# A change to a kernel

A Trainium2 kernel in Tile. Each change is traced through the code before it is run; then its result is given, and at the end why.

## The inputs

From the reference program:

~~~python
D_MODEL = 1024
BATCH = 1
SEQ = 256
DEPTH = 1
CTX_LEN = 256
GRID_W = 64
EXPAND = 2
D_INNER = EXPAND * D_MODEL
D_FOURIER = D_INNER // 4
FOURIER_GROUP = 64
N_FOURIER_GROUPS = D_FOURIER // FOURIER_GROUP
D_SSD = D_INNER - D_FOURIER
SSD_HEAD_DIM = 64
N_SSD_HEADS = D_SSD // SSD_HEAD_DIM
N_BC_GROUPS = 4
HEADS_PER_GROUP = N_SSD_HEADS // N_BC_GROUPS
D_STATE = 128
CONV_K = 3
CONV_CH = D_SSD + 2 * N_BC_GROUPS * D_STATE
CHUNK = 128
D_PROJ = 2 * D_FOURIER + D_SSD + CONV_CH + 2 * N_SSD_HEADS
PROJ_SPLITS = (D_FOURIER, 2 * D_FOURIER, 2 * D_FOURIER + D_SSD, 2 * D_FOURIER + D_SSD + CONV_CH)
EPS = 1e-6
DEPTH_2 = 2
ATTN_BLOCK = 128
ROPE_BASE = 10000.0
RMS_EPS = 1e-6
DIFF_HEADS = 4
DIFF_HEAD_DIM = 64
NA_HEADS = 8
NA_HEAD_DIM = 64
NA_WIN_ROWS_MAX = 8
NA_WIN_COLS = 16
MLA_HEADS = 8
MLA_Q_RANK = 256
MLA_KV_RANK = 128
MLA_NOPE_DIM = 64
MLA_ROPE_DIM = 32
MLA_V_DIM = 64
RET_HEADS = 4
RET_QK_DIM = 64
RET_V_DIM = 128
RET_CHUNK = 128
N_EXPERTS = 16
def setup_inputs(seed=0):
    out = dict(first_inputs(seed))
    for name, value in second_inputs(seed + 1).items():
        if name != "x":
            out[name + "_2"] = value
    return out
def setup_inputs(seed=0):
    import zlib
    import numpy as np
    out = dict(_drawn_inputs(seed))
    spreads = {}
    factors = {'ctx': 7.348,
     'c_ctx': 8.0,
     'norm_w': 2.762,
     'conv_b': 5.532,
     'd_skip': 4.593,
     'ssd_norm_w': 3.82,
     'b_fourier': 8.0,
     'ada_b_2': 3.713,
     'norm_mix_2': 8.0,
     'norm_ffn_2': 7.07,
     'final_norm_2': 2.709,
     'diff_lambda_2': 4.645,
     'diff_subln_2': 8.0,
     'na_rpb_2': 8.0,
     'mla_q_norm_2': 8.0,
     'mla_kv_norm_2': 8.0}
    for name, (base, spread) in spreads.items():
        noise = np.random.default_rng([zlib.crc32(name.encode()), seed]).standard_normal(out[name].shape)
        drawn = base * np.exp(spread * noise) if base else spread * noise
        out[name] = jnp.asarray(drawn.astype(out[name].dtype))
    for name, factor in factors.items():
        out[name] = (out[name] * factor).astype(out[name].dtype)
    return out
~~~

## The kernel

This version passes the check below. Parts that the changes do not touch are left out, as marked.

~~~python
import math
from contextlib import ExitStack
import numpy as np
import concourse.bass as bass
import concourse.tile as tile
from concourse import mybir
from concourse._compat import with_exitstack
import concourse._compat as _compat
def _quiet(msg, *args, **kwargs):
    pass
_compat.warn_once_per_call_stack = _quiet
_compat.log.warn_once_per_call_stack = _quiet
try:
    import concourse.bass as _b
    _b.log.warn_once_per_call_stack = _quiet
except Exception:
    pass
F32 = mybir.dt.float32
F32R = mybir.dt.float32r
AF = mybir.ActivationFunctionType
OP = mybir.AluOpType
AX = mybir.AxisListType
PSUM = bass.MemoryType.PSUM
EPS = 1e-6
NRING = 4
NHI = 4
def _constants():
# ... lines 28 to 32 left out
    iota1 = np.tile(np.arange(1, 33, dtype=f), (128, 1))
# ... lines 34 to 77 left out
    even = np.concatenate([np.tile(c64, (2, 1)), np.tile(s64, (2, 1)), perm, na.reshape(128, 128), flip], 1)
# ... lines 79 to 95 left out
def kernel_body(ctx, tc, A, out, dbg=None):
    nc = tc.nc
    dbg = dbg or {}
    V, S, G, PE = nc.vector, nc.scalar, nc.gpsimd, nc.tensor
    def enter(stack=None, **kw):
        return (stack or ctx).enter_context(tc.tile_pool(**kw))
# ... lines 102 to 106 left out
    PS = {"turn": 0, "stack": ExitStack()}
    def banks(**n):
        PS["stack"].close()
        PS["stack"] = ExitStack()
        PS["turn"] += 1
        PS["pool"] = enter(PS["stack"], name=f"ps{PS['turn']}", bufs=1, space=PSUM, reuse_waits="tile")
        PS["n"] = n
    def ps_(tag):
        return PS["pool"].tile([128, 512], F32, name="ps_" + tag, tag=tag, bufs=PS["n"][tag])
    def psa():
        return ps_("a")
    def psb():
        return ps_("b")
    banks(a=4, b=4)
    def mm(o, l, r, start=True, stop=True, **kw):
        PE.matmul(o, l, r, start=start, stop=stop, **kw)
    flip_eng = [0]
    def evac(o, i):
        flip_eng[0] ^= 1
        if flip_eng[0]:
            S.activation(o, i, AF.Copy)
        else:
            V.tensor_copy(o, i)
    def affine(o, i, scale, shift):
        flip_eng[0] ^= 1
        if flip_eng[0]:
            S.activation(o, i, AF.Identity, bias=shift, scale=scale)
        else:
            V.tensor_scalar(o, i, scale, shift, op0=OP.mult, op1=OP.add)
    def scaled(o, i, scale):
        flip_eng[0] ^= 1
        if flip_eng[0]:
            S.activation(o, i, AF.Copy, scale=scale)
        else:
            V.tensor_scalar(o, i, scale, None, op0=OP.mult)
    def dump(name, ap):
        if name in dbg:
            S.dma_start(dbg[name], ap)
    def bcast(ap, shape):
        return ap.to_broadcast(shape)
    def load_w(src, parts, k0=0, k=8):
        n = sum(m for _, m in parts)
        w = ring.tile([128, 2048], F32, name="w", tag="w")
        wv = w[:, :k * n].rearrange("p (k n) -> p k n", k=k)
        sv = src.rearrange("(k p) n -> p k n", p=128)[:, k0:k0 + k]
        o = 0
        for c0, m in parts:
            nc.sync.dma_start(wv[:, :, o:o + m], sv[:, :, c0:c0 + m])
            o += m
        return wv
    flip_lo = [0]
    hi_tags = ["wi", "wh"]
    def split(wv):
        k, n = wv.shape[1], wv.shape[2]
        hi_tags.append(hi_tags.pop(0))
        t = hring.tile([128, 2, 1024], F32R, name="wh", tag=hi_tags[0])
        hv, lo = (t[:, i, :k * n].rearrange("p (k n) -> p k n", k=k) for i in range(2))
        S.activation(hv, wv, AF.Copy)
        flip_lo[0] = (flip_lo[0] + 1) % 3
        (G if flip_lo[0] == 0 else V).tensor_tensor(lo, wv, hv, op=OP.subtract)
        return hv, lo
    def mm3(o, l, r, start, stop):
        mm(o, l[0], r[0], start, False)
        mm(o, l[0], r[1], False, False)
        mm(o, l[1], r[0], False, stop)
    ALL = slice(None)
    def cut(pair, *idx):
        return [t[idx] for t in pair]
    def products(wv, outs, first=True, last=True):
        k, n = wv.shape[1], wv.shape[2]
        kh = max(1, min(k, 1024 // n))
        for k0 in range(0, k, kh):
            k1 = min(k, k0 + kh)
            part = split(wv[:, k0:k1])
            for o, f in outs:
                for i in range(k0, k1):
                    l, r = f(i, cut(part, ALL, i - k0))
                    mm3(o, l, r, first and i == 0, last and i == k - 1)
            yield
    def now(gen):
        for _ in gen:
            pass
    def as_rows(yT, c0, n, k0=0):
        return lambda k, w: (cut(w, ALL, slice(c0, c0 + 128)), cut(yT, ALL, k0 + k, n if isinstance(n, slice) else slice(0, n)))
    def as_cols(yT, t, k0=0, c=ALL):
        return lambda k, w: (cut(yT, ALL, k0 + k, slice(128 * t, 128 * t + 128)), cut(w, ALL, c))
    kb = pers.tile([128, 672], F32, name="kb")
    ident = kb[:, 0:128]
    tri = kb[:, 128:640].rearrange("p (a b) -> p a b", a=4)
    iota1 = kb[:, 640:672]
    ones = pers.tile([128, 128], F32, name="ones")
    misc = pers.tile([128, 5], F32, name="misc")
    mhalf = misc[:, 0:1]
    def tr(o, i):
        n = i.shape[0]
        PE.transpose(o, i, ident[:n, :n])
    def tr_at(o, i):
        n = i.shape[0]
        mm(o, i, ident[:n, :n])
    VC = pers.tile([128, 96], F32, name="VC")
    BC = pers.tile([128, 120], F32, name="BC")
    SC = pers.tile([128, 8, 2, 32], F32, name="SC")
    x = pers.tile([128, 2, 1024], F32, name="x")
    M1 = pers.tile([128, 24, 2], F32, name="M1")
    M2 = [pers.tile([128, 48, 2], F32, name=f"M2_{l}") for l in range(2)]
    MS = pers.tile([128, 5, 8, 2], F32, name="MS")
    def tokens(ap):
        return ap.rearrange("o (t p) d -> p (o t) d", p=128)
    hts = ExitStack()
    htp = enter(hts, name="hTp", bufs=1, side="right", reuse_waits="tile")
    hT = [htp.tile([128, 8, 512], F32R, name=f"hT{i}") for i in range(2)]
    CV = htp.tile([128, 200], F32, name="CV")
    pro = ExitStack()
    pp = enter(pro, name="pro", bufs=1, reuse_waits="tile")
    cx = pp.tile([128, 2, 1024], F32, name="cx")
    v1 = pp.tile([128, 128], F32, name="v1")
    v2 = pp.tile([128, 2, 128], F32, name="v2")
    v4 = pp.tile([128, 128], F32, name="v4")
    v5 = pp.tile([24, 256], F32, name="v5")
    def rows_in(t, r0, ap, eng=G):
        n = ap.shape[0]
        eng.dma_start(t[r0:r0 + n, :], ap)
        return r0 + n
    def conditions(i, names, engs):
        v = pp.tile([16, 128], F32, name=f"v0{i}")
# ... lines 232 to 256 left out
    VCI = {"norm_w": 0}
# ... lines 258 to 290 left out
    def vcol(name, i):
        c = VCI[name] + i
        return VC[:, c:c + 1]
    early = {}
    def ada_early(l, s, slots):
        src = A["ada_w_2"][l].rearrange("(k p) n -> p k n", p=128)
        early[l, s] = []
        for b in range(2):
            pool, tag = slots[b]
            w = pool.tile([128, 2048], F32, name="wm", tag=tag).rearrange("p (k n) -> p k n", k=4)
            nc.sync.dma_start(w, src[:, 4 * b:4 * b + 4, 512 * s:512 * s + 512])
            early[l, s].append(w)
    def in_pairs(j, n=128):
        c = 256 * (j // 2) + j % 2
        return slice(c, c + 2 * n - 1, 2)
    def ada(src, s, pair, cols, bias, between=None, bank=None, ws=None):
# ... lines 307 to 317 left out
        r = rowp.tile([128, 512], F32, name="ra", tag="r")
# ... lines 319 to 324 left out
    def ada1(s, bank=None, between=None):
        ada(w_ada, s, 0, M1, BC[:, 0:24], between, bank)
    def ada2(l, s):
        ada(A["ada_w_2"][l], s, 1, M2[l], BC[:, 24 + 48 * l:72 + 48 * l], ws=early.pop((l, s), None))
    def scale_cols(i, sc, name, off, c=slice(0, 8)):
        n = c.stop - c.start
        o = VCI[name] + off + c.start
        V.scalar_tensor_tensor(MS[:, i, c], sc[:, c], 1.0, bcast(VC[:, o:o + n, None], [128, n, 2]),
                               op0=OP.add, op1=OP.mult)
    def diag(col, h):
        t = rowp.tile([128, 512], F32, name="dg", tag="r")
        G.tensor_tensor(t.rearrange("p (a b) -> p a b", a=4), bcast(ident[:, None, :], [128, 4, 128]),
                        bcast(col[:, 4 * h:4 * h + 4, None], [128, 4, 128]), op=OP.mult)
        return t
    def gate_bcast(o, col, h):
        p = psb()
        mm(p, ones, diag(col, h))
        evac(o, p)
    powed = [None]
    def rstd(ss, n, width, q=None):
        m = sm.tile([128, n], F32, name="ms")
        V.tensor_scalar(m, ss, 1.0 / width, EPS, op0=OP.mult, op1=OP.add)
        if q is None:
            q = sm.tile([128, n], F32, name="rs")
        powed[0] = G.tensor_tensor(q, m, bcast(mhalf, [128, n]), op=OP.pow).ins
        return q
    def normed(o, src, junk=None):
        ss = sm.tile([128, 2, 2], F32, name="ss4")
# ... lines 353 to 364 left out
    def mod_T(xn, dst, i, shift, st):
        for kk in range(4):
# ... lines 367 to 371 left out
            t = rowp.tile([128, 512], F32, name="r", tag="r").rearrange("p (j n) -> p j n", j=2)
# ... lines 373 to 384 left out
        V.tensor_scalar(m, z, 0.0, None, op0=OP.max)
        V.tensor_scalar(u, z, 0.0, None, op0=OP.min)
        V.tensor_tensor(u, u, m, op=OP.subtract)
        S.activation(e, u, AF.Exp)
        V.tensor_scalar(u, e, 1.0, None, op0=OP.add)
        S.activation(l, u, AF.Ln)
        V.tensor_scalar(d, u, -1.0, None, op0=OP.add)
        V.tensor_scalar(g, d, 0.0, None, op0=OP.is_equal)
        V.tensor_tensor(d, d, g, op=OP.add)
        V.reciprocal(d, d)
        V.tensor_tensor(l, l, d, op=OP.mult)
        V.tensor_tensor(l, l, g, op=OP.add)
        V.tensor_tensor(l, l, e, op=OP.mult)
        V.tensor_tensor(m, m, l, op=OP.add)
        return m
    xn = pp.tile([128, 2, 1024], F32, name="xn")
    cn = pp.tile([128, 2, 1024], F32, name="cn")
    hf = pp.tile([128, 8, 512], F32, name="hf")
# ... lines 403 to 407 left out
    after = powed[0]
# ... lines 409 to 414 left out
    def mod_half(i):
        scale_cols(0, M1[:, 8:16, :], "norm_w", 0, slice(4 * i, 4 * i + 4))
        for k in range(4 * i, 4 * i + 4):
            t = rowp.tile([128, 512], F32, name="r", tag="r")
            for st in range(2):
                c = slice(256 * st, 256 * st + 256)
                V.tensor_scalar(t[:, c], hf[:, k, c], MS[:, 0, k, st:st + 1], M1[:, k, st:st + 1], op0=OP.mult, op1=OP.add)
            S.activation(hT[0][:, k], t, AF.Copy)
            (G if k % 2 else V).tensor_tensor(hT[1][:, k], t, hT[0][:, k], op=OP.subtract)
    def chan2(parts, n):
        ps = [psa()[:, 0:n] for j in range(2)]
        return ps, products(load_w(w_in, parts),
                            [(ps[j], as_rows(hT, 128 * j, n)) for j in range(2)])
    mod_half(0)
    started = [chan2([(256 * j, 256)], 256) for j in range(1)]
    for ps, g_ in started:
# ... lines 431 to 447 left out
    hp = sp.tile([128, 2, 48], F32, name="hp")
    dsk = sp.tile([128, 24], F32, name="dsk")
    def bc_rows(src, n):
        return bass.AP(tensor=src.tensor, offset=src.offset, ap=[[0, 128], [1, n]])
# ... lines 452 to 454 left out
    trr = sp.tile([128, 2, 128], F32R, name="trr")
    V.tensor_copy(trr, tri[:, 2:4])
    ah = [sp.tile([128, 2, 48], F32R, name=f"ah{i}") for i in range(2)]
    dt = sp.tile([128, 4, 48], F32, name="dt")
    a = sp.tile([128, 4, 48], F32, name="a")
    ea = sp.tile([128, 6, 48], F32, name="ea")
    ws = sp.tile([128, 3, 48], F32, name="ws")
    def time_steps():
# ... lines 463 to 465 left out
        r = rowp.tile([128, 512], F32, name="r", tag="r")
# ... lines 467 to 470 left out
        w7 = fp_.tile([128, 7, 192], F32, name="w7", tag="uc")
# ... lines 472 to 479 left out
    def decay_sums():
        p = psb()
        def asum(c0, mat, tile_i, d, start=True, stop=True):
            mm(p[:, c0 + 24 * d:c0 + 24 * d + 24], mat, a[:, tile_i, 24 * d:24 * d + 24], start=start, stop=stop)
        for c in range(2):
# ... lines 485 to 489 left out
        asum(144, ones, 3, 0, start=False)
# ... lines 491 to 493 left out
        asum(192, ones, 2, 1, start=False)
# ... lines 495 to 500 left out
    def heads(t, g):
        return t.rearrange("p (d g r) -> p d g r", d=2, g=4)[:, :, g, :, None]
    def conv(ps, ch, dst=None):
        acc = wk.tile([128, 512], F32, name="acc", bufs=3)
        has_ctx = dst is None
        n = 512 if has_ctx else 256
        def tap(i, j):
            c = (3 * i + j) * 20 + ch
            return CV[:, c:c + 1]
# ... lines 510 to 531 left out
    def some_ada(n):
        for _ in range(min(n, len(todo))):
            f = todo.pop(0)
            f[0](*f[1:])
    def out_part(yT, k0, nk, first):
        for h in range(2):
            w = load_w(w_out, [(512 * h, 512)], k0=k0, k=nk)
            ps = [psa() for t in range(2)]
            yield from products(w, [(ps[t], as_cols(yT, t)) for t in range(2)])
            for t in range(2):
                d = acc_o[:, t, 512 * h:512 * h + 512]
                if first:
                    evac(d, ps[t])
                else:
                    V.tensor_tensor(d, d, ps[t], op=OP.add)
    fs = ExitStack()
    fp_ = enter(fs, name="b1f", bufs=1, reuse_waits="tile")
    wdt = fp_.tile([128, 8, 48], F32, name="wdt")
    S.dma_start(wdt, w_in.rearrange("(k p) n -> p k n", p=128)[:, :, 5120:5168])
    wdh = fp_.tile([128, 8, 48], F32R, name="wdh")
    S.activation(wdh, wdt, AF.Copy)
    wdl = fp_.tile([128, 8, 48], F32R, name="wdl")
    V.tensor_tensor(wdl, wdt, wdh, op=OP.subtract)
    def fourier():
        kd = fp_.tile([128, 1280], F32, name="kd")
# ... lines 557 to 559 left out
        uT = fp_.tile([128, 4, 256], F32, name="uT")
        zT = fp_.tile([128, 4, 256], F32, name="zT")
# ... lines 562 to 568 left out
        uc = fp_.tile([128, 2, 2, 512], F32, name="uc", tag="uc")
        mT = fp_.tile([128, 4, 256], F32, name="mT")
        xf = [fp_.tile([128, 4, 256], F32R, name=f"xf{i}") for i in range(2)]
# ... lines 572 to 604 left out
    def hd(ap):
        return ap.rearrange("p (r e) -> p r e", e=64)
    def hd2(ap):
        return ap.rearrange("p d (r e) -> p d r e", e=64)
    GA = {}
    def dense_group(g):
        gp = (wa, wb)[g % 2]
        xs = gp.tile([128, 4, 384], F32, name="xs")
        Bt = gp.tile([128, 4, 128], F32, name="Bt")
        bT = gp.tile([128, 256], F32, name="bT")
        cT = gp.tile([128, 256], F32, name="cT")
        zs = gp.tile([128, 2, 384], F32, name="zs")
# ... lines 617 to 631 left out
        ps = psa()[:, 0:256]
        yield from products(load_w(w_in, [(4608 + 128 * g, 128)]), [(ps, as_rows(hT, 0, 256))])
        conv(ps, 16 + g, cT)
        ps = [psa()[:, 0:384] for t in range(2)]
# ... lines 636 to 641 left out
    def decay_group(g):
        for c in range(2):
            parts = []
            for d in range(2):
                hi_tags.append(hi_tags.pop(0))
                t = hring.tile([128, 2, 1024], F32R, name="wh", tag=hi_tags[0])
# ... lines 648 to 664 left out
    def ssd_group(g):
        xs, Bt, bT, cT, zs = GA.pop(g)
        def weighted(src, w):
            t = wk.tile([128, 2, 384], F32, name="w3")
            G.tensor_tensor(hd2(t), src, bcast(w, [128, 2, 6, 64]), op=OP.mult)
            return t
        h0 = GA["wm"].tile([128, 2, 384], F32, name="h0")
        xw = [weighted(bcast(hd(xs[:, 2 + i])[:, None], [128, 2, 6, 64]), heads(ws[:, 1 + i], g)) for i in range(2)]
        cb = GA["wm"].tile([128, 2, 2, 128], F32, name="cb")
        ps = psb()
# ... lines 675 to 679 left out
        def mask(c):
            w = wk.tile([128, 2, 384], F32, name="w3").rearrange("p a (r l) -> p (a r) l", l=128)
            for r in range(6):
                h = 6 * g + r
                S.activation(w[:, r], cb[:, c, 0], AF.Copy, scale=dt[:, c, h:h + 1])
                V.scalar_tensor_tensor(w[:, r], cb[:, c, 1], dt[:, c, 24 + h:25 + h], w[:, r], op0=OP.mult, op1=OP.add)
            V.tensor_tensor(GA["mt"][:, c], GA["mt"][:, c], w, op=OP.mult)
# ... lines 687 to 694 left out
        hs = GA["wm"].tile([128, 2, 384], F32, name="hs")
# ... lines 696 to 703 left out
        gy = GA["wm"].tile([128, 2, 384], F32, name="gy")
        ss = sm.tile([128, 2], F32, name="ssg")
        for c in range(2):
# ... lines 707 to 709 left out
            y = GA["wm"].tile([128, 2, 384], F32, name="y")
# ... lines 711 to 729 left out
        xg = [GA["wm"].tile([128, 3, 256], F32R, name=f"xg{i}") for i in range(2)]
# ... lines 731 to 739 left out
    def out_group(g):
        yield from out_part(GA.pop(g), 4 + 3 * g, 3, False)
    held = [0]
    def weave(main, other=(), rate=1.0, n_ada=0.0):
# ... lines 744 to 756 left out
    def chain(*gens):
        for g_ in gens:
            yield from g_
    def open_wm():
        fs.close()
        GA["wm"] = enter(b1, name="b1m", bufs=1, reuse_waits="tile")
        GA["mt"] = GA["wm"].tile([128, 2, 6, 128], F32, name="mt")
        yield
# ... lines 765 to 769 left out
    c_n = tcp.tile([128, 2, 1024], F32, name="c_n")
    def ctx_norm():
        nc.sync.dma_start(c_n, tokens(A["ctx_2"]))
        yield
        normed(c_n, c_n, psb)
        yield
    for g in range(3):
        prev = [out_group(g - 1)] if g else []
        more = [ctx_norm()] if g == 1 else []
# ... lines 779 to 791 left out
    def pair8(pool, tag):
        return [pool.tile([128, 8, 256], F32R, name=f"{tag}{i}", tag=f"{tag}{i}") for i in range(2)]
    def even_dense(st, eT, KV, Q, rope=None):
        def chan(i, dst, scale, rot):
            for j2 in range(2):
                ps = [psa()[:, 0:256] for j in range(2)]
                yield from products(load_w(e_in, [(512 * i + 256 * j2, 256)]),
                                    [(ps[j], as_rows(eT, 128 * j, 256)) for j in range(2)])
                for j in range(2):
# ... lines 801 to 805 left out
                    if rot:
# ... lines 807 to 809 left out
                        t = rowp.tile([128, 512], F32, name="tmp", tag="r")
# ... lines 811 to 813 left out
        def tok(i, dst):
            for j in range(2):
                ps = [psa()[:, 0:256] for t in range(2)]
                yield from products(load_w(e_in, [(512 * i + 256 * j, 256)]),
                                    [(ps[t], as_cols(eT, t)) for t in range(2)])
                for t in range(2):
                    evac(dst[:, 512 * t + 256 * j:512 * t + 256 * j + 256], ps[t])
# ... lines 821 to 831 left out
    Qc = e1.tile([128, 8, 256], F32, name="Q", tag="q1")
    KVc = e2.tile([128, 4, 1024], F32, name="KV", tag="kv1")
# ... lines 834 to 838 left out
    xr = bo.tile([128, 2, 1024], F32, name="xr")
    S.dma_start(xr, tokens(A["x"]))
    fnw = bo.tile([128, 1024], F32, name="fnw")
    S.dma_start(fnw, bc_rows(A["final_norm_w"], 1024))
    ss = sm.tile([128, 2], F32, name="ss")
    for h in range(2):
        g1t = bo.tile([128, 512], F32, name="g1t", bufs=2)
# ... lines 846 to 856 left out
    def out_proj(pool, yT, src, col, dst, gts=None):
        for h in range(2 if gts is not None else 0):
            gate_bcast(gts[:, h], col, h)
        for h in range(2):
            if gts is None:
                gt = pool.tile([128, 512], F32, name="gt")
                gate_bcast(gt, col, h)
            else:
                gt = gts[:, h]
            ps = [psa() for t in range(2)]
            for b in range(2):
                w = load_w(src, [(512 * h, 512)], k0=4 * b, k=4)
                yield from products(w, [(ps[t], as_cols(yT, t, 4 * b)) for t in range(2)], b == 0, b == 1)
            for t in range(2):
                d = dst[:, t, 512 * h:512 * h + 512]
                tmp = rowp.tile([128, 512], F32, name="tmp", tag="r")
                V.tensor_tensor(tmp, ps[t], gt, op=OP.mult)
                V.tensor_tensor(d, d, tmp, op=OP.add)
    def softmax_p(wp, ps, n, scale, name, npr=3):
        mx = sm.tile([128, 1], F32, name="mx", bufs=6)
        V.reduce_max(mx, ps[:, :n], axis=AX.X)
        nb = sm.tile([128, 1], F32, name="nb", bufs=6)
        V.tensor_scalar(nb, mx, -scale, None, op0=OP.mult)
        pr = wp.tile([128, 512], F32, name=name, tag="pr", bufs=npr)
        su = sm.tile([128, 1], F32, name="su", bufs=6)
        S.activation(pr[:, :n], ps[:, :n], AF.Exp, bias=nb, scale=scale, accum_out=su)
        return pr, su
    def transposed(wp, pr, nk):
        pt = psb()
        for i in range(nk):
            tr(pt[:, 128 * i:128 * i + 128], pr[:, 128 * i:128 * i + 128])
        o = wp.tile([128, 4, 128], F32, name="prT", bufs=2)
        evac(o[:, :nk], pt[:, :128 * nk].rearrange("p (a b) -> p a b", b=128))
        return o
    def to_T(src, dst, cols=None):
        for kk in range(4):
# ... lines 893 to 897 left out
            hi, lo = (d[:, 2 * kk:2 * kk + 2].rearrange("p a b -> p (a b)") for d in dst)
            c = None if cols is None else cols(2 * kk)
            if c is None:
                S.activation(hi, p, AF.Copy)
                V.tensor_tensor(lo, p, hi, op=OP.subtract)
# ... lines 903 to 905 left out
    RWC = tri[:, 0].rearrange("p (k n) -> p k n", k=8)
    AFF = [BC[:, 32 * s:32 * s + 32].rearrange("p (t e) -> p t e", t=2) for s in range(2)]
    RW = [tri[:, 2].rearrange("p (k n) -> p k n", k=8), RWC]
    def router_rows(l):
        nc.sync.dma_start(RW[l].rearrange("p (m i) n -> p m (i n)", i=2), A["moe_router_2"][l].rearrange("(m p i) n -> p m (i n)", p=128, i=2))
    router_rows(0)
    RWS = {}
    POS = [tri[:, 1, 32 * s:32 * s + 32].rearrange("p (t e) -> p t e", t=2) for s in range(2)]
    RSH = [tri[:, 1, 64 + 16 * s:80 + 16 * s] for s in range(2)]
    def router(l, s):
        t = rowp.tile([128, 512], F32, name="rs_", tag="r")
        G.tensor_tensor(t[:, 0:128].rearrange("p (k n) -> p k n", k=8), RW[l],
                        bcast(M2[l][:, 24:32, s, None], [128, 8, 16]), op=OP.mult)
        V.reduce_sum(t[:, 128:144], t[:, 0:128].rearrange("p (k n) -> p n k", k=8), axis=AX.X)
        p = psb()
        mm(p[:, 0:16], ones, t[:, 128:144])
        V.tensor_copy(RSH[s], p[:, 0:16])
        RWS[s] = RWC if s else RW[l]
        G.tensor_tensor(RWS[s], RW[l], bcast(MS[:, 2 + 2 * l, :, s, None], [128, 8, 16]), op=OP.mult)
    TB = {}
    QS = [misc[:, 1 + 2 * s:3 + 2 * s] for s in range(2)]
    def route(l, s, src, at="a", tag="b", jt="b"):
        TB[s] = tag
        aff, pos = AFF[s], POS[s]
        ss = sm.tile([128, 2, 2], F32, name="ss4")
        lt = ps_(at)
        for kk in range(4):
            xT = rowp.tile([128, 512], F32, name="xT", tag="r")
            p = ps_(TB[s])
            for j in range(2):
                for t in range(2):
# ... lines 937 to 941 left out
            if kk % 2 == 1:
                h = kk // 2
                junk = ps_(jt)
                for t in range(2):
                    S.activation(junk, src[:, t, 512 * h:512 * h + 512], AF.Square, accum_out=ss[:, t, h:h + 1])
# ... lines 947 to 957 left out
        st_ = sm.tile([128, 4], F32, name="st_")
# ... lines 959 to 965 left out
        aT = rowp.tile([128, 512], F32, name="aT", tag="r")[0:16].rearrange("p (a b) -> p a b", a=2)
        p = ps_(TB[s])
        for t in range(2):
            tr(p[:16, 128 * t:128 * t + 128], aff[:, t])
        m8 = sm.tile([16, 8], F32, name="m8")
# ... lines 971 to 975 left out
        sel = sm.tile([128, 2, 16], F32, name="sel", bufs=2)
        p = ps_(TB[s])
        for t in range(2):
            tr(p[:, 16 * t:16 * t + 16], aT[:, 0, 128 * t:128 * t + 128])
        V.tensor_scalar(sel, p[:, 0:32].rearrange("p (t e) -> p t e", t=2), 0.0, None, op0=OP.is_lt)
        p = ps_(TB[s])
        mm(p[:, 0:32], tri[:, 3], sel.rearrange("p t e -> p (t e)"), stop=False)
        mm(p[:, 16:32], ones, sel[:, 0], start=False)
        V.scalar_tensor_tensor(pos, p[:, 0:32].rearrange("p (t e) -> p t e", t=2), 1.0, sel, op0=OP.add, op1=OP.mult)
        yield
    def moe(l, streams, stk):
        ns = len(streams)
        nj = 4 // ns
        W = 32 * ns
        N = 1024 // nj
        mp = enter(stk, name=f"moe{l}", bufs=1, reuse_waits="tile")
        xe = {}
        def inputs(part):
            if ns == 2:
                v = mp.tile([128, 2048], F32, name="xe", tag=("xe0", "xf0", "xe0", "xf1")[part])
            elif part == 0:
                v = mp.tile([128, 1024], F32, name="xe", tag="xe0")
            elif part == 1:
                v = xe["y"][:, 1024:2048]
            else:
                if part == 2:
                    xe["f"] = mp.tile([128, 2048], F32, name="xf", tag="xf0")
                v = xe["f"][:, 1024 * (part - 2):1024 * (part - 1)]
            xe[part] = v.rearrange("p (k e w) -> p k e w", k=8, e=4)
        Ps = {}
        gts = mp.tile([128, 2, 512], F32, name="gts", tag="xe0")
        G2 = SC.rearrange("p a b c -> p (a b c)")[:, 0:N]
        shift = M2[l][:, 24:32, :]
        i_sc = 2 + 2 * l
        def chosen(part, of=tuple(reversed(range(ns)))):
            if part not in xe:
                inputs(part)
                P = mp.tile([128, ns, 2, 4, 32], F32, name="P", tag="P")
                for s in range(ns):
                    Ps[s, part] = P[:, s]
            for s in of:
                P = Ps[s, part]
                for t in range(2):
                    V.tensor_tensor(P[:, t], bcast(iota1[:, None, :], [128, 4, 32]),
                                    bcast(POS[s][:, t, 4 * part:4 * part + 4, None], [128, 4, 32]), op=OP.is_equal)
                    V.tensor_scalar(P[:, t], P[:, t], QS[s][:, t:t + 1], None, op0=OP.mult)
        def gather(s, part, k, ps=None):
            ps = (ps_("g" if ns == 2 else "a")[:, 0:128] if ps is None else ps).rearrange("p (e w) -> p e w", w=32)
            for t in range(2):
                mm(ps, streams[s][:, t, in_pairs(k)], Ps[s, part][:, t], start=t == 0, stop=t == 1)
            affine(xe[part][:, k, :, 32 * s:32 * s + 32], ps, MS[:, i_sc, k, s:s + 1], shift[:, k, s:s + 1])
        def gates(qt):
            p = psa() if ns == 1 else psb()
            for s in range(ns):
                Pg = rowp.tile([128, 512], F32, name="Pg", tag="r")
                for t in range(2):
                    g_ = Pg[:, 128 * t:128 * t + 128].rearrange("p (e w) -> p e w", w=32)
                    e4 = slice(4 * qt, 4 * qt + 4)
                    V.tensor_tensor(g_, bcast(iota1[:, None, :], [128, 4, 32]),
                                    bcast(POS[s][:, t, e4, None], [128, 4, 32]), op=OP.is_equal)
                    G.tensor_tensor(g_, g_, bcast(AFF[s][:, t, e4, None], [128, 4, 32]), op=OP.mult)
                    tr(p[:, 256 * s + 128 * t:256 * s + 128 * t + 128], Pg[:, 128 * t:128 * t + 128])
            PgT = rowp.tile([128, 512], F32, name="PgT", tag="r")
            evac(PgT[:, 0:256 * ns], p[:, 0:256 * ns])
            return PgT
        def gate2():
            p = psb()
            for s in range(ns):
                for h in range(2):
                    dg = diag(M2[l][:, 40:48, s], h)
                    for j in range(nj * h // 2, nj * (h + 1) // 2):
                        o = 32 * (ns * j + s)
                        mm(p[o:o + 32, :N], ones[:, 0:32], dg[:, N * j - 512 * h:N * j - 512 * h + N])
            evac(G2, p[:, :N])
        apart_ = [(mp, "ye")] + [(mp, f"xf{i}") for i in range(2 * ns - 1)]
        slots = {"first": [], "all": []}
        def load_m(src, k0, apart=False):
            if not slots["first"]:
                slots["first"] += slots["all"]
            pool, tag = slots["first"].pop(0)
            w = pool.tile([128, 2048], F32, name="wm", tag=tag).rearrange("p (k n) -> p k n", k=2)
            sv = src.rearrange("(m p i) n -> p m i n", p=128, i=2)[:, k0 // 2]
            if apart:
                for k in range(2):
                    nc.sync.dma_start(w[:, k], sv[:, k])
            else:
                nc.sync.dma_start(w, sv)
            return w
        def ffn(lhs, src, before=None, last=False):
            ps = psa()
            for kk in range(4):
                w = load_m(src, 2 * kk, last and kk == 3)
                for k in range(2):
                    if before and 2 * kk + k + 1 < 8:
                        before(2 * kk + k + 1)
                    for j in range(nj):
                        mm(ps[W * j:W * j + W, :N], lhs(2 * kk + k), w[:, k, N * j:N * j + N],
                           start=kk == 0 and k == 0, stop=kk == 3 and k == 1)
            return ps
        def ahead(tag):
            chosen(0, (1,))
            for k in range(8):
                if k % 4 == 0:
                    p = ps_(tag)
                gather(1, 0, k, p[:, 128 * (k % 4):128 * (k % 4) + 128])
                if k % 2:
                    yield
        def run():
            yes = {}
            if ns == 1:
                acc = [psb() for j in range(4)]
            def work(name, n):
                return rowp.tile([128, 512], F32, name=name, tag="r")[:, :n]
            chosen(0, (0,))
            late = [(s, part, k) for part in ((1, 3, 2) if ns == 2 else (1, 2, 3)) for k in range(8) for s in range(ns)]
            turn = [0.0]
            def first(k):
                if k < 7:
                    gather(0, 0, k + 1)
            def more(_):
                if late and e >= ((0, 1, 4, 3) if ns == 2 else (0, 1, 1, 1))[late[0][1]]:
                    turn[0] += 0.8
                    if turn[0] >= 1.0:
                        turn[0] -= 1.0
                        s, part, k = late.pop(0)
                        if part not in xe:
                            chosen(part)
                        gather(s, part, k)
            gather(0, 0, 0)
            first(0)
            for e in range(16):
                def xk(k):
                    return xe[e // 4][:, k, e % 4]
                hook = more if e else first
                p1 = ffn(xk, A["moe_w1_2"][l, e], hook)
                hid = work("hid", N)
                S.activation(hid, p1[:, :N], AF.Silu)
                p3 = ffn(xk, A["moe_w3_2"][l, e])
                V.tensor_tensor(hid, hid, p3[:, :N], op=OP.mult)
                nblk = N // 128
                pt = psa() if ns == 1 else ps_("t")
                for c in range(nblk):
                    tr(pt[:, 128 * c:128 * c + 128], hid[:, in_pairs(c)])
                hidT = work("hidT", N).rearrange("p (c w) -> p c w", c=nblk)
                evac(hidT, pt[:, :N].rearrange("p (c w) -> p c w", c=nblk))
                py = ffn(lambda K: hidT[:, K % nblk, W * (K // nblk):W * (K // nblk) + W], A["moe_w2_2"][l, e],
                         more, last=e == 15)
                if e == 0:
                    gate2()
                if e == 0 or ns == 2 and e % 4 == 0:
                    xe["y"] = mp.tile([128, 2048], F32, name="ye", tag=("ye", "xf2")[e // 4 % 2])
                    ye = yes[e // 4] = xe["y"].rearrange("p (s n) -> p s n", s=2)
                o = 32 * (e % 4)
                for j in range(nj):
                    for s in range(ns):
                        i = 32 * (ns * j + s)
                        V.tensor_tensor(ye[o:o + 32, s, N * j:N * j + N], py[i:i + 32, :N], G2[i:i + 32, :], op=OP.mult)
                qt = (e + 1) // 4 - 1 if ns == 1 or e > 5 else 0
                if e % 4 < 3 and (ns == 1 or e != 5) or ns == 2 and e == 3:
                    continue
                assert ns == 1 or not late
                PgT = gates(qt)
                for s in reversed(range(ns)):
                    for t in range(2):
                        for h in range(2):
                            ps = acc[2 * t + h] if ns == 1 else psb()
                            mm(ps, PgT[:, 256 * s + 128 * t:256 * s + 128 * t + 128],
                               yes[qt if ns == 2 else 0][:, s, 512 * h:512 * h + 512],
                               start=ns > 1 or e == 3, stop=ns > 1 or e == 15, skip_group_check=ns == 1)
                            if ns > 1 or e == 15:
                                d = streams[s][:, t, 512 * h:512 * h + 512]
                                V.tensor_tensor(d, d, ps, op=OP.add)
            stk.close()
# ... lines 1149 to 1153 left out
    ke = l2.tile([128, 896], F32, name="ke")
# ... lines 1155 to 1158 left out
    lp = rowp.tile([128, 512], F32, name="lp", tag="r")[:, 0:256].rearrange("p (a b) -> p a b", a=4)
# ... lines 1160 to 1162 left out
    lam = l2.tile([128, 4], F32, name="lam")
# ... lines 1164 to 1168 left out
    subl = l1.tile([128, 1], F32, name="subl")
    V.tensor_scalar(subl, vcol("diff_subln_2", 0), 1.0 - lam_init, None, op0=OP.mult)
    xn = l2.tile([128, 2, 1024], F32, name="xn", tag="q0")
# ... lines 1172 to 1174 left out
    KVx = l2.tile([128, 4, 1024], F32, name="KV", tag="kv0")
    Qx = l2.tile([128, 8, 256], F32, name="Q", tag="q0")
    def even_attend(st, Q, Y, nb_t=None):
# ... lines 1178 to 1180 left out
        def scores(kind, ch, qs, bias=None):
            pss = [psa(), psa()]
            hs_ = [slice(64 * c, 64 * c + 64) for c in range(2)]
            for c in range(2 if bias is not None else 0):
                mm(pss[c][:, 0:256], flipm, bias[c], stop=False)
            for i, kv in enumerate(KVs):
                for c in range(2):
                    mm(pss[c][:, 256 * i:256 * i + 256], Q[hs_[c], 4 * kind + ch, qs],
                       kv[hs_[c], kind, 256 * ch:256 * ch + 256], start=i > 0 or bias is None)
            return pss
        def values(o, aT, kind, c):
            for i in range(nk):
                mm(o, aT[:, i], KVs[i // 2][:, 2 + kind, 512 * (i % 2) + c:512 * (i % 2) + c + o.shape[1]],
                   start=i == 0, stop=i == nk - 1)
        for t in range(2):
            qs = slice(128 * t, 128 * t + 128)
            po = psb()
            r0 = sm.tile([128, 4], F32, name="r0")
            for h in range(4):
                pr = [softmax_p(l2, ps, n, 1.0, "pr") for ps in scores(0, h, qs)]
                rc = sm.tile([128, 1], F32, name="rc", bufs=6)
# ... lines 1202 to 1210 left out
            ss = sm.tile([128, 4], F32, name="ss4")
            for h in range(4):
                tmp = rowp.tile([128, 512], F32, name="tmp", tag="r")
# ... lines 1214 to 1217 left out
            su8 = sm.tile([128, 8], F32, name="su8")
            for hh in range(4):
                prs = [softmax_p(l2, ps, n, 1.0, "pr")
                       for ps in scores(1, hh, qs, None if nb_t is None else [nb_t[:, t, 2 * hh + c] for c in range(2)])]
                for c, (pr, su) in enumerate(prs):
                    h = 2 * hh + c
# ... lines 1224 to 1231 left out
    Yc = l1.tile([128, 2, 1024], F32, name="Y")
# ... lines 1233 to 1237 left out
    nb_t = l3.tile([128, 2, 8, 256], F32, name="nb_t")
# ... lines 1239 to 1248 left out
    xc = xcp.tile([128, 2, 1024], F32, name="xc")
    S.dma_start(xc, tokens(A["ctx_2"]))
    Yx = l1.tile([128, 2, 1024], F32, name="Y")
# ... lines 1252 to 1267 left out
    mx = enter(ms, name="mx0", bufs=4, reuse_waits="tile")
    early_slots = [(e1, "E0"), (e1, "E1"), (e1, "q1")] or [(mx, "wx")] * 4
    for i, (_, l_, s_) in enumerate(todo[-held[0]:][:1]):
        ada_early(l_, s_, early_slots[2 * i:2 * i + 2])
    def out_and_route(out, rt, other, rate):
        a_ = 0.0
        for n, _ in enumerate(out):
            a_ += rate
            while a_ >= 1.0:
                next(other, None)
                a_ -= 1.0
            if n in (4, 5):
                next(rt)
        for _ in other:
            pass
# ... lines 1283 to 1309 left out
    on = enter(ons, name="on", bufs=1, reuse_waits="tile")
    xn1 = on.tile([128, 2, 1024], F32, name="xn1", tag="N")
# ... lines 1312 to 1314 left out
    oT = [ohp.tile([128, 8, 512], F32R, name=f"oT{i}") for i in range(2)]
    op_, or_, ol = [enter(ods, name="od" + n, bufs=1, reuse_waits="tile") for n in "arl"]
    o_in = A["odd_w_in_2"].rearrange("o d n -> (o d) n")
    for st, src in ((1, xn1), (0, None)):
        if src is None:
            src = op_.tile([128, 2, 1024], F32, name="xn0", tag="kT")
            normed(src, x)
        mod_T(src, lambda k: cut(oT, ALL, k, slice(256 * st, 256 * st + 256)), 3, M2[1][:, 0:8, :], st)
    ko = ol.tile([128, 552], F32, name="ko")
    S.dma_start(ko, A["k_odd"][:, 0:552])
    cos3, sin3, perm3 = ko[64:96, 0:256], ko[64:96, 256:512], ko[64:96, 512:544]
    exq = ko[:, 544:552].rearrange("p (a t d) -> p a t d", a=2, t=2)
    wu = or_.tile([128, 2560], F32, name="wu", tag="W")
# ... lines 1328 to 1333 left out
    lg = or_.tile([128, 2, 4], F32, name="lg")
    dec = or_.tile([128, 2, 2, 2, 4], F32, name="dec")
    cqT = ol.tile([128, 2, 256], F32, name="cqT")
    ckT = ol.tile([128, 512], F32, name="ckT")
    krT = ol.tile([128, 512], F32, name="krT")
    kr = krT[64:96, :]
    rqT = or_.tile([128, 2, 256], F32, name="rqT")
    rkT = or_.tile([128, 2, 256], F32, name="rkT")
    kw = or_.tile([128, 2, 2, 256], F32, name="kw")
    rv = or_.tile([128, 4, 512], F32, name="rv")
    Y = on.tile([128, 2, 1024], F32, name="Yo", tag="N")
    rg = Y[:, :, 512:1024]
    def decays():
        lt = rowp.tile([128, 512], F32, name="sp8", tag="r")
        lgt = lt[:, 64:72]
        S.dma_start(lgt, bc_rows(A["ret_decay_logit_2"], 8))
        V.tensor_scalar(lgt, lgt, -1.0, None, op0=OP.mult)
        sp8 = softplus(lt[:, 0:48].rearrange("p (a b) -> p a b", a=6), lgt)
        V.tensor_scalar(lg.rearrange("p a b -> p (a b)"), sp8, -1.0, None, op0=OP.mult)
        for h in range(4):
            V.tensor_tensor(dec[:, :, :, :, h].rearrange("p a t d -> p (a t) d"), exq.rearrange("p a t d -> p (a t) d"),
                            bcast(lg[:, None, :, h], [128, 4, 2]), op=OP.mult)
        S.activation(dec, dec, AF.Exp)
        V.tensor_scalar(dec[:, 1], dec[:, 1], 0.125, None, op0=OP.mult)
    decays()
    pl = [psa() for i in range(4)]
    for b in range(2):
        w = load_w(o_in, [(0, 416)], k0=4 * b, k=4)
        now(products(w, [(pl[i][:, (0 if i < 2 else 256):416],
                          as_cols(oT, i, 4 * b, slice(0 if i < 2 else 256, 416))) for i in (2, 3, 0, 1)], b == 0, b == 1))
    def latents():
        pk, pc, pq = psb(), psb(), psb()
        for i in range(4):
            ps = pl[i]
            t = rowp.tile([128, 512], F32, name="lat", tag="r")
            ss = sm.tile([128, 2], F32, name="ss")
# ... lines 1370 to 1393 left out
        tmp = rowp.tile([128, 512], F32, name="tmp", tag="r")
# ... lines 1395 to 1398 left out
    U = {}
    def ups():
        U["kT"] = kT = op_.tile([96, 8, 512], F32, name="kT", tag="kT")
        U["qT"] = qT = op_.tile([96, 8, 256], F32, name="qT")
        U["vm"] = vm = op_.tile([128, 4, 512], F32, name="vm")
        G.tensor_copy(kT[64:96, :, :], bcast(kr[:, None, :], [32, 8, 512]))
        for hh in range(4):
            ps = psa()
            for i in range(2):
                h = 2 * hh + i
# ... lines 1409 to 1415 left out
            tmp = rowp.tile([128, 512], F32, name="tmp", tag="r")
# ... lines 1417 to 1420 left out
        for hh in range(4):
            ps = psa()
            mm(ps, wkv[:, 128 * hh:128 * hh + 128], ckT)
            for i in range(2):
                evac(kT[0:64, 2 * hh + i], ps[64 * i:64 * i + 64])
            yield
        for i in range(4):
            ps = psa()
            mm(ps, ckT[:, 128 * i:128 * i + 128], wkv[:, 512:1024])
            evac(vm[:, i], ps)
            yield
    def ret_dense():
        pq = [psa()[:, 0:256] for j in range(2)]
        yield from products(load_w(o_in, [(416, 256)]), [(pq[j], as_rows(oT, 128 * j, 256)) for j in range(2)])
        for j in range(2):
            evac(rqT[:, j], pq[j])
        w = load_w(o_in, [(672, 256)])
        pq = [psa()[:, 0:256] for j in range(4)]
        yield from products(w, [(pq[j], as_rows(oT, 128 * j, 256)) for j in range(2)]
                            + [(pq[j], as_cols(oT, j)) for j in range(2, 4)])
# ... lines 1441 to 1446 left out
        for c0, dst, n in ((928, rv, 4), (1184, rv, 4), (1440, rg, 2), (1696, rg, 2)):
            h = slice(256, 512) if c0 in (1184, 1696) else slice(0, 256)
            w = load_w(o_in, [(c0, 256)])
            pq = [psa()[:, 0:256] for i in range(n)]
# ... lines 1451 to 1461 left out
    def retention():
        rel = rowp.tile([128, 512], F32, name="rel", tag="r")
        nc.sync.dma_start(rel, A["k_odd"][:, 552:1064])
        D = or_.tile([128, 4, 512], F32, name="D", tag="W")
        for h in range(4):
            tmp = rowp.tile([128, 512], F32, name="tmp", tag="r")
# ... lines 1468 to 1471 left out
        sst = rs_.tile([128, 2, 2, 128], F32, name="sst")
        ps = psa()
# ... lines 1474 to 1494 left out
        for t in range(2):
            qs = slice(128 * t, 128 * t + 128)
            cr = rs_.tile([128, 2, 2, 2, 128], F32, name="cr")
# ... lines 1498 to 1517 left out
            ss = sm.tile([128, 2, 2], F32, name="ss4")
# ... lines 1519 to 1526 left out
    def mla():
        kT, qT, vm = U["kT"], U["qT"], U["vm"]
        scale = 96.0 ** -0.5
        for t in range(2):
            qs = slice(128 * t, 128 * t + 128)
            po = psb()
            su8 = sm.tile([128, 8], F32, name="su8")
# ... lines 1534 to 1572 left out
    fw = fn.tile([128, 1024], F32, name="fw")
    G.dma_start(fw, bc_rows(A["final_norm_2"], 1024))
    o = fn.tile([128, 2, 1024], F32, name="o")
    for t in range(2):
        ss = sm.tile([128, 2], F32, name="ss")
# ... lines 1578 to 1587 left out
_INS = ["x", "c", "ctx", "c_ctx", "norm_w", "w_ada", "b_ada", "w_in", "conv_w", "conv_b", "dt_bias", "a_log",
# ... lines 1589 to 1592 left out
def kernel(**inputs):
# ... lines 1594 to 1599 left out
    for name, arr in feeds.items():
        arrays[f"in_{name}_dram"] = arr
        aps[name] = nc.dram_tensor(f"in_{name}_dram", arr.shape, mybir.dt.from_np(arr.dtype), kind="ExternalInput").ap()
    out = nc.dram_tensor("out_0_dram", (1, 256, 1024), F32, kind="ExternalOutput").ap()
# ... lines 1604 to 1608 left out
~~~

## The check

Each version is built for the chip and then run in the instruction-level simulator with its race detector on. The run must end, and the outputs must be finite and agree with the reference within bounds. A version can fail by a data race, a semaphore race, a deadlock, NaN or inf, wrong values, a read of memory that it has not written, or a refusal by the build. The simulator fills memory that was never written with NaN and refuses most reads of bytes that still belong to an earlier tile. Tile gives a tile its slot at its first write; tiles of one tag take their slots in the order in which the code first writes them, while other ready work may be reordered; a deadlock over slots is found when the kernel is built. The race detector takes semaphore waits and drains, with what follows from them, as order. Queue order serves between TensorE's matmuls and transposes, except in the row-tile case below; on another engine it does not order a compute instruction's write after an earlier compute instruction's read, whatever the distance. It also counts as data races, when nothing orders them, two engines on one PSUM bank and 32-partition quadrant, reads included; two matmuls from different row tiles of one tiling mode into one bank and quadrant; and two Pool instructions in which different Q7 cores both read or both write the same 16 partitions, the cores being counted from each operand's start partition. A wait on an engine's compute instruction covers its earlier compute instructions. Most reads of SBUF or PSUM bytes last written under another tensor's name are refused, padding included.

## Change 1, to the kernel above

~~~diff
--- before.py
+++ after.py
@@ -1024,13 +1024,13 @@
             for t in range(2):
                 mm(ps, streams[s][:, t, in_pairs(k)], Ps[s, part][:, t], start=t == 0, stop=t == 1)
             affine(xe[part][:, k, :, 32 * s:32 * s + 32], ps, MS[:, i_sc, k, s:s + 1], shift[:, k, s:s + 1])
-        def gates(qt):
+        def gates(qt, e=None):
             p = psa() if ns == 1 else psb()
             for s in range(ns):
                 Pg = rowp.tile([128, 512], F32, name="Pg", tag="r")
                 for t in range(2):
                     g_ = Pg[:, 128 * t:128 * t + 128].rearrange("p (e w) -> p e w", w=32)
-                    e4 = slice(4 * qt, 4 * qt + 4)
+                    e4 = slice(4 * qt, 4 * qt + 4) if e is None else slice(e, e + 1)
                     V.tensor_tensor(g_, bcast(iota1[:, None, :], [128, 4, 32]),
                                     bcast(POS[s][:, t, e4, None], [128, 4, 32]), op=OP.is_equal)
                     G.tensor_tensor(g_, g_, bcast(AFF[s][:, t, e4, None], [128, 4, 32]), op=OP.mult)
@@ -1125,26 +1125,53 @@
                 if e == 0 or ns == 2 and e % 4 == 0:
                     xe["y"] = mp.tile([128, 2048], F32, name="ye", tag=("ye", "xf2")[e // 4 % 2])
                     ye = yes[e // 4] = xe["y"].rearrange("p (s n) -> p s n", s=2)
+                if e == 15:
+                    break
                 o = 32 * (e % 4)
                 for j in range(nj):
                     for s in range(ns):
                         i = 32 * (ns * j + s)
                         V.tensor_tensor(ye[o:o + 32, s, N * j:N * j + N], py[i:i + 32, :N], G2[i:i + 32, :], op=OP.mult)
-                qt = (e + 1) // 4 - 1 if ns == 1 or e > 5 else 0
-                if e % 4 < 3 and (ns == 1 or e != 5) or ns == 2 and e == 3:
+                qt = {3: 0, 7: 1, 11: 2, 14: 3}.get(e) if ns == 1 else {5: 0, 7: 1, 11: 2, 14: 3}.get(e)
+                if qt is None:
                     continue
                 assert ns == 1 or not late
+                K = 96 if qt == 3 else 128
                 PgT = gates(qt)
+                if e == 14:
+                    PgE = gates(None, 15)
                 for s in reversed(range(ns)):
                     for t in range(2):
                         for h in range(2):
                             ps = acc[2 * t + h] if ns == 1 else psb()
-                            mm(ps, PgT[:, 256 * s + 128 * t:256 * s + 128 * t + 128],
-                               yes[qt if ns == 2 else 0][:, s, 512 * h:512 * h + 512],
-                               start=ns > 1 or e == 3, stop=ns > 1 or e == 15, skip_group_check=ns == 1)
-                            if ns > 1 or e == 15:
+                            mm(ps, PgT[0:K, 256 * s + 128 * t:256 * s + 128 * t + 128],
+                               yes[qt if ns == 2 else 0][0:K, s, 512 * h:512 * h + 512],
+                               start=ns > 1 or e == 3, stop=ns > 1, skip_group_check=ns == 1)
+                            if ns > 1:
                                 d = streams[s][:, t, 512 * h:512 * h + 512]
                                 V.tensor_tensor(d, d, ps, op=OP.add)
+            y15 = work("y15", N)
+            V.tensor_tensor(y15, py[:, :N], G2, op=OP.mult)
+            if ns == 1:
+                for n in range(2):
+                    for i in range(4):
+                        j, t = ((0, 0), (2, 0), (1, 1), (3, 1))[i]
+                        t = (t + n) % 2
+                        mm(acc[2 * t + j // 2][:, N * (j % 2):N * (j % 2) + N], PgE[32 * j:32 * j + 32, 128 * t:128 * t + 128],
+                           y15[32 * j:32 * j + 32], start=False, stop=True, skip_group_check=True, tile_position=(32 * j, 0))
+                    if n == 0:
+                        mm(psa()[:, 0:8], ones, iota1[:, 0:8])
+            for t in range(2):
+                pss = acc[2 * t:2 * t + 2] if ns == 1 else [ps_("bbgg"[i]) for i in range(4)]
+                for s in reversed(range(ns)):
+                    for j in range(nj if ns > 1 else 0):
+                        i = 32 * (ns * j + s)
+                        mm(pss[2 * s + j], PgE[i:i + 32, 256 * s + 128 * t:256 * s + 128 * t + 128], y15[i:i + 32],
+                           tile_position=(i, 0))
+                for s in reversed(range(ns)):
+                    for h in range(2):
+                        d = streams[s][:, t, 512 * h:512 * h + 512]
+                        V.tensor_tensor(d, d, pss[h if ns == 1 else 2 * s + h], op=OP.add)
             stk.close()
         return run, gts, apart_, slots, ahead
     el1, el2, el3 = ExitStack(), ExitStack(), ExitStack()
~~~

### Trace

1. The diff in order.
 - `gates(qt, e=None)`: `e4` becomes one expert when `e` is given. Tag "r" and one PSUM tile ("a" for ns 1, "b" for ns 2).
 - `if e == 15: break`: skips the last `ye` write, so `py` stays for later use.
 - `qt` comes from dicts, flushing at e = 3 (ns 1) or 5 (ns 2), then 7, 11, 14. `K = 96` for qt 3. `PgE = gates(None, 15)` at e = 14.
 - Flush matmul: partitions 0:K, `stop=ns > 1`.
 - `y15 = work("y15", N)`, tag "r", `py * G2` over 128 partitions.
 - ns 1: eight 32-row matmuls into `acc`, with one full matmul into a new `psa()` between the two rounds.
 - ns 2: per t, four 32-row matmuls into tags "b","b","g","g"; then the adds for both cases.

2. `gates(None, 15)`: is `4 * qt` evaluated with None? The conditional evaluates only `slice(e, e + 1)`. `POS[s][:, t, 15:16, None]` is [128,1,1], broadcast to [128,4,32], so the four 32-column blocks of `Pg` are the same matrix. After `tr`, rows 32j..32j+31 of `PgE` hold expert 15's gates for every j. The values are as needed.

3. Is the K = 96 slice sound? At e = 12, 13, 14 `o` = 0, 32, 64, so `ye` rows 0..95 hold experts 12 to 14. In ns 1, rows 96..127 still hold expert 11; in ns 2, `yes[3]` (made at e = 12, tag "xf2") has those rows unwritten. Both `PgT[0:K]` and `yes[...][0:K]` stop at 96, so neither stale nor unwritten bytes enter. Experts 0 to 3 flush at e = 3 or 5, 4 to 7 at 7, and 8 to 11 at 11. Every expert is summed once. The assertion `not late` for ns 2 first applies at e = 5, as in the old condition, which skipped 3 and took 5.

4. `y15` coverage. ns 1: nj = 4, W = 32, N = 256; `ffn` writes `ps[32j:32j+32, :256]` for j = 0..3, all 128 rows. ns 2: nj = 2, W = 64, N = 512, again 128 rows. `gate2` fills `o = 32 * (ns * j + s)`, i.e. 0, 32, 64, 96, then evacuates all of `G2`. One PSUM input and one SBUF input on VectorE is legal.

5. Tag "r": does holding `PgE` from e = 14 past e = 15 lock slots? After it come `hid`, `hidT`, `y15`. The rowp size is in a left-out line. `hid` is released by its transposes before `hidT` is evacuated from `pt`, and `hidT` by the w2 matmuls before `y15`. So one slot beside `PgE` lets them proceed if slots come from a free pool. `retention` holds `rel` beside `tmp`, which suggests at least two. No cycle is shown.

6. ns 2 banks. `i = 32 * (2j + s)`: s = 1 gives 32 and 96 into pss[2], pss[3] (tag g); s = 0 gives 0 and 64 into pss[0], pss[1] (tag b). Each is N = 512, a whole bank, so each row tile has its own tile. Tag g exists: `gather` uses `ps_("g")` for ns 2. At t = 1 a bank may come back under another row tile, but its release follows the VectorE add, which waited for the earlier matmul; the chain is semaphored. Even with one g slot, the add of pss[2] depends only on its own matmul, so no cycle forms. `start` and `stop` default to True.

7. ns 1 values. Block j of `py` is output columns 256j, and `acc[2t + j//2][:, 256*(j%2):...]` is that place. With `start=False` the bits set since e = 3's `start=True` make the matmul add. Over n = 0 and 1 each j meets both t. The sums are right if nothing collides.

8. ns 1 banks. n = 0: (j0,t0) to acc[0], (j2,t0) to acc[1], (j1,t1) to acc[2], (j3,t1) to acc[3]; four banks, four row tiles. n = 1: (j0,t1) to acc[2], (j2,t1) to acc[3], (j1,t0) to acc[0], (j3,t0) to acc[1]. So acc[0] gets row tile 0 and then row tile 1, and acc[2] gets row tile 1 and then row tile 0, on all four quadrants. The Trainium skill's PSUM page says different row tiles may not access one bank at the same time, software must synchronize them, and a collision is an error even at disjoint columns. What orders the two rounds?

9. Semaphores first. All eight are TensorE instructions on the same operands `PgE` and `y15`; between two TensorE writes Tile gives queue order only, which does not serve across row tiles. No wait inside round 2 names a consumer of round 1, since the adds come after both rounds.

10. The only candidate is `mm(psa()[:, 0:8], ones, iota1[:, 0:8])`, a full-array matmul that would pass between the rounds. Does it stay there? It reads `ones` and `iota1`, long written, and writes a fresh tag-a tile nobody reads. It shares no tile with `acc`, `PgE` or `y15`, so no dependency edge ties it to either round. Its only constraint is tag order: it comes after `py`'s first write and needs a tag-a slot, such as one whose earlier tile (p1, p3 or pt) has already been read.

11. Round 1 needs `y15`, which needs the last `py` matmul and then a VectorE multiply. During the w2 loads (`load_m` waits on DMA) and during that multiply TensorE has nothing of higher priority ready, while the separator is ready. A priority scheduler that takes ready work would issue it there, before round 1. Then round 1's (j1,t1) into acc[2] and round 2's (j0,t1) into acc[2] lie two matmuls apart, with neither a full-array matmul nor a wait between.

12. In that case the detector sees two row tiles of one tiling mode on one bank and quadrant unordered. If the scheduler keeps the separator in place and the detector counts it as order across row tiles, the kernel passes. The e = 14 matmuls (96 rows) into `acc` are likely not the issue, since they are not 32-row matmuls as in round 1.

13. Legality: `tile_position=(32 * j, 0)` matches operands starting at partition 32j and an output starting at partition 0. The builder's view of row 96 in fp32 is not shown; the Trainium skill allows 0/32/64/96.

14. Weighing: values, reads and slots close. The open place is the untied separator in the ns 1 tail, which is likely pulled forward into the wait for `y15`, leaving row tiles 0/1 and 2/3 to share `acc` banks unordered. The forecast is a data race on PSUM banks, with a pass as the alternative.

Verdict before the run: it fails with a data race (chance of passing: 36 in 100).

### Result

The version failed with a data race.

~~~text
PsumBankConflict: PSUM bank conflict (core 0): PE WRITE(ps_b_11356) and the earlier PE WRITE(ps_b_11356) both use PSUM bank 1, partitions 0-31, and nothing orders them: the earlier instruction is PE instruction #7960 and engine PE is only synchronized with PE instructions through #7957. PSUM collision: two Tensor Engine matmuls from different row tiles (stationary operands at SBUF partitions 32 and 0, tiling mode 32x128) write the same PSUM bank quadrant (partitions 0-127 and 0-127) without ordering. The PE array runs different row tiles of one tiling mode concurrently; on trn2 this is NRT error 1004 (PSUM_COLLISION) at 4 or more fp32 columns per matmul and silently wrong sums at 1-2 columns.
Prior Instruction I-13746 :  PE Matmult out=[dt.float32@ps_b_11356_set+256:[[512, 128], [1, 256]]] in=[dt.float32@y15_13742_set+16384:[[512, 32], [1, 256]], dt.float32@PgT_13604_set+16512:[[512, 32], [1, 128]]] start_tensor_calc=False stop_tensor_calc=True tile_size=(32, 128) tile_position=(32, 0) 
Current Instruction I-13750 :  PE Matmult out=[dt.float32@ps_b_11356_set:[[512, 128], [1, 256]]] in=[dt.float32@y15_13742_set:[[512, 32], [1, 256]], dt.float32@PgT_13604_set+128:[[512, 32], [1, 128]]] start_tensor_calc=False stop_tensor_calc=True tile_size=(32, 128) tile_position=(0, 0)  update:S[PE_49]+=5
~~~

## Trying a fix

Step 11 found it: I-13746 is (j1,t1), row tile 32, columns 256 up; I-13750 is (j0,t1), row tile 0. Both write `acc[2]`, bank 1. PE #7960 lies past the synchronized #7957. Each bank needs a semaphored consumer between rounds, not the untied `psa()` matmul.

~~~diff
--- before.py
+++ after.py
@@ -1160,10 +1160,13 @@
                         mm(acc[2 * t + j // 2][:, N * (j % 2):N * (j % 2) + N], PgE[32 * j:32 * j + 32, 128 * t:128 * t + 128],
                            y15[32 * j:32 * j + 32], start=False, stop=True, skip_group_check=True, tile_position=(32 * j, 0))
-                    if n == 0:
-                        mm(psa()[:, 0:8], ones, iota1[:, 0:8])
-            for t in range(2):
-                pss = acc[2 * t:2 * t + 2] if ns == 1 else [ps_("bbgg"[i]) for i in range(4)]
+                    for i in range(4):
+                        j, t = ((0, 0), (2, 0), (1, 1), (3, 1))[i]
+                        t = (t + n) % 2
+                        d = streams[0][:, t, N * j:N * j + N]
+                        V.tensor_tensor(d, d, acc[2 * t + j // 2][:, N * (j % 2):N * (j % 2) + N], op=OP.add)
+            for t in range(2 if ns > 1 else 0):
+                pss = [ps_("bbgg"[i]) for i in range(4)]
                 for s in reversed(range(ns)):
-                    for j in range(nj if ns > 1 else 0):
+                    for j in range(nj):
                         i = 32 * (ns * j + s)
                         mm(pss[2 * s + j], PgE[i:i + 32, 256 * s + 128 * t:256 * s + 128 * t + 128], y15[i:i + 32],
@@ -1172,5 +1175,5 @@
                     for h in range(2):
                         d = streams[s][:, t, 512 * h:512 * h + 512]
-                        V.tensor_tensor(d, d, pss[h if ns == 1 else 2 * s + h], op=OP.add)
+                        V.tensor_tensor(d, d, pss[2 * s + h], op=OP.add)
             stk.close()
         return run, gts, apart_, slots, ahead
~~~

Each VectorE add waits for its bank's first-round matmul, and the second-round matmul waits for that add because Tile serializes two engines within a bank even at disjoint columns, as `ahead` already needs. Eight adds cover each 256-column block once; the accumulation bits survive the reads. No PSUM tile is added. The risks are a dependency tracked only by bytes, or a later fault in the tail. A pass is likely. Chance of passing: 85 in 100.

The patched version passed the check.

The run confirms that the two rounds are now ordered in the simulator; it was not run on a chip. The patch cures the fault: each second-round matmul waits for the add on its bank. It gives up the back-to-back rounds and uses eight 256-column adds for four. "Each bank needs a semaphored consumer" is too strong: separate banks per row tile would also serve. The ns 2 lines already have those. Dropping the `psa()` matmul was not tested alone.

## Why change 1 failed

The deciding rule, in the check and the PSUM page of the Trainium skill, is that queue order does not serve across different row tiles of one tiling mode that write one bank and 32-partition quadrant: software must synchronize them, and different columns of the bank do not help. The old kernel was protected because it had only full-row matmuls into `acc`, hence no second row tile.

A chip could be harmed too where the two matmuls overlap: the PSUM page measured error 1004 at 4 or more columns, and here there are 256. Not run on a chip.

The trace in hindsight. The forecast was right, and by the right cause. Steps 8 to 10 decided it, and they hold: the bank assignment of the two rounds, the absence of a wait, and a separator tied to neither round.

Steps 11 and 14 guess that the separator was pulled forward; the message neither confirms nor needs it, so that stays open, as does whether the detector would count it as order in step 12. Step 5 rests on a left-out pool line and a guess about its size. The patched version keeps `PgE` and `y15` in tag "r" and the ns 2 matmuls on tags "b" and "g", which settles the slots of steps 5 and 6 at the build, and the banks of step 6 for the simulator only.

To carry over. When a change adds matmuls on row tiles (32-row slices here), list for each PSUM bank and 32-partition quadrant which row tiles of one tiling mode write it. Where two different ones do, ask for a wait or an explicit drain between them, or give each row tile its own bank; an unrelated matmul placed between them creates no such wait.
